# A change to a kernel

A Trainium2 kernel in raw Bass. Each change is traced through the code before it is run; then its result is given, and at the end why.

## The inputs

From the reference program:

~~~python
D_MODEL = 1024
BATCH = 1
SEQ = 512
DEPTH = 1
HEAD_DIM = 64
FOX_HEADS = 8
NSA_HEADS = 8
NSA_KV_HEADS = 2
CMP_BLOCK = 32
CMP_STRIDE = 16
CMP_HIDDEN = 256
SLC_BLOCK = 64
SLC_TOPK = 16
WINDOW = 512
Q_BLOCK = 128
N_GROUPS = 4
EXPERTS_PER_GROUP = 4
N_EXPERTS = N_GROUPS * EXPERTS_PER_GROUP
TOP_K_IN_GROUP = 2
D_EXPERT = 512
RMS_EPS = 1e-6
NEG_INF = -1e30
FORCE_SCORE = 1e4
FOX_W = FOX_HEADS * HEAD_DIM
NSA_W = NSA_HEADS * HEAD_DIM
NSA_KV_W = NSA_KV_HEADS * HEAD_DIM
IN_COLS = (FOX_W, FOX_W, FOX_W, FOX_HEADS,
           NSA_W, NSA_KV_W, NSA_KV_W, NSA_KV_W, NSA_KV_W, NSA_KV_W, NSA_KV_W, 3 * NSA_HEADS,
           D_MODEL, D_MODEL)
D_IN = sum(IN_COLS)
A_HEADS = 8
A_HEAD_DIM = 64
A_WIDTH = A_HEADS * A_HEAD_DIM
DECAY_LORA = 64
ICLR_LORA = 64
DECAY_SCALE = 0.6065306597
GN_EPS = 64e-5
B_HEADS = 8
QK_NOPE_DIM = 64
QK_ROPE_DIM = 32
V_HEAD_DIM = 64
Q_LORA_RANK = 256
KV_LORA_RANK = 128
B_WIDTH = B_HEADS * V_HEAD_DIM
ROPE_THETA = 10000.0
NORM_EPS = 1e-6
def setup_inputs(seed=0):
    out = dict(first_inputs(seed))
    for name, value in second_inputs(seed + 1).items():
        if name != "x":
            out[name + "_2"] = value
    return out
def setup_inputs(seed=0):
    import zlib
    import numpy as np
    out = dict(_drawn_inputs(seed))
    spreads = {}
    factors = {'fox_q_g': 6.794,
     'fox_k_g': 3.632,
     'nsa_q_g': 7.496,
     'nsa_k_g': 5.155,
     'b_router': 8.0,
     'b_gate_2': 23.002,
     'k_k_2': 47.704,
     'gn_bias_2': 57.281,
     'g_q_2': 8.0,
     'g_kv_2': 6.847,
     'w0_2': 3.307,
     'w_decay_up_2': 5.807,
     'w_iclr_up_2': 2.775,
     'k_a_2': 8.0,
     'gn_gain_2': 8.0}
    for name, (base, spread) in spreads.items():
        noise = np.random.default_rng([zlib.crc32(name.encode()), seed]).standard_normal(out[name].shape)
        drawn = base * np.exp(spread * noise) if base else spread * noise
        out[name] = __import__('jax').numpy.asarray(drawn.astype(out[name].dtype))
    for name, factor in factors.items():
        out[name] = (out[name] * factor).astype(out[name].dtype)
    return out
~~~

## The kernel

This version passes the check below. Parts that the changes do not touch are left out, as marked.

~~~python
from contextlib import ExitStack
import numpy as np
import concourse.bass as bass
from concourse import mybir
F32 = mybir.dt.float32
BF16 = mybir.dt.bfloat16
U32 = mybir.dt.uint32
I32 = mybir.dt.int32
ALU = mybir.AluOpType
ACT = mybir.ActivationFunctionType
AX = mybir.AxisListType
EPS = 1e-6
# ... lines 13 to 53 left out
    def __init__(self, eng, own):
        self.eng, self.own, self.n, self.seen = eng, own, 0, {}
    def wait_ge(self, sem, n):
        if self.seen.get(sem.name, 0) < n:
            self.eng.wait_ge(sem, n)
            self.seen[sem.name] = n
    def after(self):
        if self.n:
            self.eng.wait_ge(self.own, self.n)
    def chain(self, f):
        self.after()
        self.n += 1
        return f().then_inc(self.own, 1)
# ... lines 67 to 70 left out
    def __init__(self, banks, rings, full, empty):
        self.banks, self.rings, self.sfull, self.sfree = banks, rings, full, empty
        self.at = {r: 0 for r in rings}
        self.uses = [0] * len(banks)
        self.table = {}
    def take(self, pe, ring, key):
        b = self.rings[ring][self.at[ring] % len(self.rings[ring])]
        self.at[ring] += 1
        assert key not in self.table, key
        self.uses[b] += 1
        self.table[key] = (b, self.uses[b])
        if self.uses[b] > 1:
            pe.wait_ge(self.sfree[b], self.uses[b] - 1)
        return self.banks[b]
    def ap(self, key):
        return self.banks[self.table[key][0]]
    def full(self, key):
        return self.sfull[self.table[key][0]]
    def free(self, key):
        return self.sfree[self.table[key][0]]
    def filled(self, key):
        b, u = self.table[key]
        return self.sfull[b], u
    def drained(self, key):
        b, u = self.table[key]
        return self.sfree[b], u
class Weights:
    def __init__(self, slots, sems):
        self.slots, self.sems, self.count = slots, sems, [0] * len(slots)
        self.table, self.before, self.held, self.ends, self.n = {}, {}, {}, {}, 0
# ... lines 101 to 104 left out
        self.before[name], self.held[s] = self.held.get(s), name
        v = self.slots[s][:, 0:k * cols].rearrange("p (k n) -> p k n", n=cols)
        self.table[name] = (s, v, self.count[s])
    def ap(self, name):
        return self.table[name][1]
    def sem(self, name):
        return self.sems[self.table[name][0]]
    def loaded(self, name):
        return self.sem(name), self.table[name][2]
    def last(self, name, key):
        self.ends[name] = key
    def old(self, name):
        return self.ends[self.before[name]] if self.before[name] else None
class Hand:
    def __init__(self, sem):
        self.sem, self.n = sem, 0
# ... lines 121 to 123 left out
def weave(first, second, take=1, of=1):
    a, b = True, True
    n = 0
    while a or b:
        if a:
            a = next(first, None) is not None
        n += 1
        if b and (n * take % of < take or not a):
            b = next(second, None) is not None
# ... lines 133 to 139 left out
    for _ in steps(items, *stages):
        pass
def after_steps(n, g):
    for _ in range(n):
        yield 1
    yield from g
class Place:
    def __init__(self, t, n, at=0):
        self.t, self.n, self.at = t, n, at
# ... lines 149 to 162 left out
def flat(ap):
    return ap.rearrange("p a b -> p (a b)")
def wcols(w, c0, n, rows=1024):
    return w[0:rows, c0:c0 + n].rearrange("(k p) n -> p k n", p=128)
def build(nc, a, coff, out, xs_dram, ys_dram):
    with ExitStack() as ctx:
        sem = lambda name: ctx.enter_context(nc.semaphore(name))
        pt, vt, st, gt = nc.tensor, nc.vector, nc.scalar, nc.gpsimd
        pe = Eng(nc.tensor, sem("tensor_own"))
        ve = Eng(nc.vector, sem("vector_own"))
        ac = Eng(nc.scalar, sem("scalar_own"))
        po = Eng(nc.gpsimd, sem("gpsimd_own"))
        sy = Eng(nc.sync, sem("sync_own"))
        ncst = sum(v[1] for v in coff.values())
        sb = lambda name, shape, dt=F32: ctx.enter_context(nc.sbuf_tensor(name, shape, dt))
        cst = sb("cst", [128, ncst])
        C = {k: cst[:, o:o + n] for k, (o, n) in coff.items()}
        ident = C["ident"]
# ... lines 181 to 183 left out
        X = sb("X", [128, 4, 1024])
        HT = sb("HT", [128, 8, 512])
        NW = 3
        CAP, OV = 96, 10
# ... lines 188 to 191 left out
        PT = sb("PT", [128, 96])
        BR = sb("BR", [128, 28])
        SM = sb("SM", [128, 1024])
        ARN = 29050
        AR = sb("AR", [128, ARN])
        banks = [ctx.enter_context(nc.psum_tensor(f"pb{i}", [128, 512], F32))[:, :] for i in range(8)]
        P = Psum(banks, {"S": (0, 1, 2), "T": (3, 4, 5), "O": (6, 7)},
                 [sem(f"bank{i}_full") for i in range(8)], [sem(f"bank{i}_free") for i in range(8)])
# ... lines 200 to 223 left out
        s_z = sem("zeros_written")
# ... lines 225 to 256 left out
        s_keep = sem("rows_kept")
# ... lines 258 to 265 left out
        s_feat = sem("features_ready")
        s_sig2 = sem("sigmoids2_ready")
        s_ob = sem("gated_heads_ready")
        s_za = sem("first_gates_ready")
        s_tanh = sem("decay_tanh_ready")
# ... lines 271 to 275 left out
        s_rk = sem("receptance_products_ready")
# ... lines 277 to 284 left out
        s_td = sem("inverses_stored")
# ... lines 286 to 291 stand in the diff
        s_out2 = sem("branch_rows_ready")
# ... lines 293 to 301 left out
        ALLT = range(4)
        mm = pt.matmul
        bar = {"n": 0}
        part = {}
# ... lines 306 to 310 left out
        def rstd_ve(dst, ss, n, m, y, s=1.0, eps=EPS, sem_out=None):
# ... lines 312 to 323 left out
        W = Weights([Wt[:, i, :] for i in range(NW)] + [AR[:, 4096 * i:4096 * i + 4096] for i in range(4)]
                    + [flat(HT), AR[:, 25344:25600]], s_wt)
# ... lines 326 to 340 left out
        W.n = 0
# ... lines 342 to 348 left out
        W.n = 0
# ... lines 350 to 364 left out
        def proj_pe(key, ring, lT, t, nk, w, c0, n):
            s = P.take(pe, ring, key)
            for k in range(nk):
                r = mm(s[:, 0:n], lT[:, k, t * 128:(t + 1) * 128], w[:, k, c0:c0 + n], start=k == 0, stop=k == nk - 1)
            r.then_inc(P.full(key), 1)
# ... lines 370 to 421 left out
            vt.tensor_copy(identb[:, :], C["ident"])
            vt.tensor_scalar(nidentb[:, :], C["ident"], -1.0, None, ALU.mult)
# ... lines 424 to 429 left out
        class Norm:
            def __init__(self, tag, n, gcol, at, junk_at=None, to=HT):
                scr = Place(AR, ARN, at)
                self.tag, self.n, self.gcol, self.to = tag, n, gcol, to
                self.buf = scr.take(2, 1024)
                if junk_at is not None:
                    scr = Place(AR, ARN, junk_at)
                self.junk = scr.take(1024)
                self.ss, self.rs, self.m, self.y = (scr.take(4) for _ in range(4))
# ... lines 439 to 468 left out
            def turned(self, t, e):
                e.wait_ge(*P.drained(("norm", self.tag, t, 0)))
                e.wait_ge(*P.drained(("norm", self.tag, t, 1)))
        class HeadTurn:
            def __init__(self, scr, nh):
                self.sq = [scr.take(nh * 64) for _ in range(2)]
                self.u = [scr.take(512) for _ in range(2)]
                self.nh, self.twice = nh, 8 // nh
                self.sm = [small.take(nh) for _ in range(4)]
                self.na = self.nv = self.np = 0
# ... lines 479 to 519 left out
            def __init__(self, scr, place):
                self.sc = [scr.take(2, 512) for _ in range(3)]
                self.pT = [scr.take(2, 512) for _ in range(2)]
                self.R = scr.take(512)
                self.nm = {i: place.take(8) for i in order_i}
                self.rs = {i: place.take(8) for i in order_i}
                self.ri = [place.take(8) for _ in range(2)]
# ... lines 527 to 641 left out
        def turn4_pe(key, src, n, ring="T"):
# ... lines 643 to 651 left out
        ar = Place(AR, ARN)
# ... lines 653 to 1085 left out
            def __init__(self, tag, n, n_left, names, sums, firsts, after):
                self.tag, self.n, self.nl, self.names, self.after = tag, n, n_left, names, after
                self.S1, self.S2, self.S4 = sums[0:3]
                self.T1, self.T2, self.T4 = sums[3:6]
                self.p1 = firsts
                self.b11, self.b21 = W.ap(names[0])[:, 0:4, :], W.ap(names[0])[:, 4:8, :]
                self.b12, self.b22 = W.ap(names[1])[:, 0:4, :], W.ap(names[1])[:, 4:8, :]
            def key(self, bank, i):
                return (self.tag, bank, i)
            def part(self, j, i):
                return s_part, 8 * self.n + 2 * j + i + 1
            def first(self, i):
                return s_first, 2 * self.n + i + 1
            def read(self, j, i):
                return s_sum7, 6 * self.n + 2 * j + i + 1
            def left(self, j):
                return s_left, 4 * self.nl + j
            def right(self, j):
                return s_right, 4 * self.n + j
# ... lines 1105 to 1126 left out
                def product(bank, l, r, go_on=False):
                    for k in range(4):
                        m = mm(bank, l[:, k, :], r[:, k, :], start=k == 0 and not go_on, stop=k == 3,
                               skip_group_check=go_on)
                    return m
# ... lines 1132 to 1176 left out
            def first_ac(self, i, before):
                ac.wait_ge(*self.part(0, i))
                if before is not None:
                    ac.wait_ge(*P.drained(before.key("y", i)))
                st.copy(self.p1[i], P.ap(self.key("x", i))).then_inc(s_first, 1)
# ... lines 1182 to 1184 left out
        ar = Place(AR, ARN, 3 * 4096)
# ... lines 1186 to 1280 left out
        small.at = smark
# ... lines 1282 to 1558 left out
        ar = Place(AR, ARN, 4 * 4096)
# ... lines 1560 to 1853 left out
        ar = Place(AR, ARN)
        oA = ar.take(4, 512)
# ... lines 1856 to 1868 left out
        norm3 = Norm("n3", 2, 16, 20000)
# ... lines 1870 to 1936 left out
        def rope_ve(dst, src, t, nh, u, sem_out=None):
# ... lines 1938 to 2064 left out
        small2 = Place(SM, 992)
# ... lines 2066 to 2076 left out
        def mla_att_ve():
            def fin(i, key, R):
# ... lines 2079 to 2084 left out
                vt.tensor_tensor(o, o, szT[:, :, i * 128:(i + 1) * 128], ALU.mult).then_inc(s_ob, 1)
# ... lines 2086 to 2090 left out
        ar = Place(AR, ARN, base2)
        rT, kaT, vT, cumT, aT, beT, alT = (ar.take(4, 512) for _ in range(7))
# ... lines 2093 to 2099 stand in the diff
        tail_at = ar.at
# ... lines 2101 to 2124 stand in the diff
            for k in range(8):
                r = mm(s, W.ap(name)[:, k, c0:c0 + 128], HT[:, k, :], start=k == 0, stop=k == 7)
# ... lines 2127 to 2239 stand in the diff
                    ac.wait_ge(s_knm, n - 1)
                st.activation(bufs[n % 2], alT[:, n, :], ACT.Square).then_inc(s_ksq, 1)
            def exponents(n):
                c_ = scs[n % 2]
                ac.wait_ge(s_dec, n + 1)
# ... lines 2245 to 2297 stand in the diff
            ve.chain(lambda: vt.tensor_tensor(q8, m_, y_, ALU.mult))
            ve.chain(lambda: vt.tensor_tensor(q8, q8, y_, ALU.mult))
# ... lines 2300 to 2309 stand in the diff
                for j in range(2):
                    ve.wait_ge(*P.drained(("lora", n, j)))
# ... lines 2312 to 2324 stand in the diff
                ve.after()
# ... lines 2326 to 2334 stand in the diff
                vt.tensor_copy(dend[:, n, :], cumT[:, n, :].rearrange("p (c q) -> p c q", q=32)[:, :, 31])
# ... lines 2336 to 2354 stand in the diff
# ... lines 2355 to 2357 left out
            ve.chain(lambda: vt.memset(flat(Tp)[:, 0:1024:33], 1.0))
        vTM = aT
        xp = Place(X[:, :, :].rearrange("p a b -> p (a b)"), 4096)
# ... lines 2361 to 2365 left out
        Lc, TTc = vp.take(4, 256), vp.take(4, 256)
# ... lines 2367 to 2378 left out
        obp = Place(flat(oB), 2048)
        gnb = obp.take(1024)
        bgr = [obp.take(512) for _ in range(2)]
        mx = Place(AR, ARN, tail_at).take(4, 1024)
        oAT = oBT
        bgate = a["b_gate_2"].unsqueeze(0)
# ... lines 2385 to 2396 stand in the diff
# ... lines 2397 to 2401 left out
        def inverse_sy():
            for hp in range(2):
                sy.wait_ge(*P.drained(("L", hp)))
            nc.sync.dma_start(Ld.rearrange("(t p) f -> p t f", p=128), Lc).then_inc(s_ld, 16)
# ... lines 2406 to 2414 left out
        def inverse_ve():
            ve.wait_ge(s_lp, 128)
            for t0, t1 in rows_of:
                for t in range(t0, t1):
# ... lines 2419 to 2423 left out
                    vt.reduce_sum(Tp[:, 0:t, t], tm, AX.X).then_inc(s_inv, 1)
                yield 1
# ... lines 2426 to 2431 stand in the diff
                s = {i: P.take(pe, "T", ("r", 4 * t + i)) for i in group}
                for j, (l, x) in enumerate(((beTM, Zt), (kaTM, vTM))):
                    for n, hp in heads2:
                        for i in group:
                            q, h = slice(32 * i, 32 * i + 32), 2 * n + hp
# ... lines 2437 to 2441 left out
            for t in ALLT:
# ... lines 2443 to 2450 left out
                for n in range(4):
                    for i in range(4):
                        for j, x in enumerate((alT, rT)):
                            for hp in range(2):
                                k0, c0 = 128 * t + 32 * i, 64 * n + 32 * j
# ... lines 2456 to 2519 left out
                for l, x, w_ in ((RBt, Zt, 0), (AKRK, vTM, 1)):
                    for h in range(8):
                        for i in range(4):
                            q = slice(32 * i, 32 * i + 32)
                            lhs = l[q, h, 32:64] if w_ else l[q, h, q]
# ... lines 2525 to 2529 left out
                for i in range(4):
# ... lines 2531 to 2541 left out
                    if i == 3:
                        pe.wait_ge(*P.drained(("q", t)))
                        for n, hp in heads2:
                            k = slice(64 * hp, 64 * hp + 64)
                            for j in range(4):
                                if 4 * t + j > 0:
                                    q = slice(32 * j, 32 * j + 32)
                                    r = mm(y[hp][q, 64 * n:64 * n + 64], Qt[k, n, q],
                                           Rs[(4 * t + j - 1) % 5][k, n, :], start=False, stop=True, skip_group_check=True)
# ... lines 2551 to 2555 left out
# ... lines 2556 to 2562 stand in the diff
                d4 = drow[:, :, 4 * t:4 * t + 4]
                cs = slice(t * 128, (t + 1) * 128)
# ... lines 2565 to 2577 left out
                gt.tensor_tensor(Qt.rearrange("p n (i q) -> p n i q", q=32),
                                 rT[:, :, cs].rearrange("p n (i q) -> p n i q", q=32), bc(d4, 32),
                                 ALU.mult).then_inc(s_pre, 1)
                for i in range(4):
# ... lines 2582 to 2590 stand in the diff
                    if t > 0:
                        ac.wait_ge(*P.filled(("r", 4 * t - 1)))
                    st.copy(d_, P.ap((nm_, t))).then_inc(P.free((nm_, t)), 1)
# ... lines 2594 to 2598 left out
                st.copy(Bt[:, :, 0:64], v8(P.ap(("al", t)))).then_inc(P.free(("al", t)), 1)
                ac.wait_ge(*P.filled(("akv", t)))
                st.copy(Bt[:, :, 64:128], v8(P.ap(("akv", t)))).then_inc(P.free(("akv", t)), 1)
# ... lines 2602 to 2615 left out
                for i in range(4):
                    b = 4 * t + i
                    if b < 15:
                        ac.wait_ge(*P.filled(("r", b)))
                        st.copy(Rs[b % 5], P.ap(("r", b))[:, 0:256].rearrange("p (n v) -> p n v", v=64)).then_inc(
# ... lines 2621 to 2636 left out
# ... lines 2637 to 2646 stand in the diff
# ... lines 2647 to 2649 left out
                    vt.tensor_tensor(AKRK.rearrange("p (n two) t -> p n two t", two=2)[:, :, hp, :],
                                     P.ap(("akrk", t, hp))[:, 0:256].rearrange("p (n t) -> p n t", t=64),
                                     mid(C["mask32"], 4), ALU.mult).then_inc(P.free(("akrk", t, hp)), 1)
                for hp in range(2):
                    ve.wait_ge(*P.filled(("rb", t, hp)))
                    vt.tensor_tensor(RBt.rearrange("p (n two) t -> p n two t", two=2)[:, :, hp, :],
                                     P.ap(("rb", t, hp)).rearrange("p (n t) -> p n t", t=128),
                                     mid(C["tri32"], 4), ALU.mult).then_inc(P.free(("rb", t, hp)), 1)
# ... lines 2658 to 2725 left out
        def dense_pe(ended):
# ... lines 2727 to 2758 left out
        def dense_ac(ended):
# ... lines 2760 to 2804 left out
        def dense_ve(ended):
# ... lines 2806 to 2942 left out
        def sync_first():
# ... lines 2944 to 2965 left out
            turned = ("mt", uitems[-1])
# ... lines 2967 to 2975 left out
        def tensor_second():
            latent_norm_pe()
            mla_pe()
# ... lines 2979 to 2985 stand in the diff
            mla_ac()
# ... lines 2987 to 2993 stand in the diff
            mla_ve()
# ... lines 2995 to 3005 stand in the diff
        def sync_second():
# ... lines 3007 to 3014 left out
            sy.wait_ge(*P.filled(W.old("lora")))
            nc.sync.dma_start(wl[0:64, :], a["w_decay_up_2"]).then_inc(W.sem("lora"), 16)
            nc.sync.dma_start(wl[64:128, :], a["w_iclr_up_2"]).then_inc(W.sem("lora"), 16)
# ... lines 3018 to 3062 left out
    for key, arr in arrays.items():
# ... lines 3064 to 3070 left out
~~~

## The check

Each version is built for the chip and then run in the instruction-level simulator with its race detector on. The run must end, and the outputs must be finite and agree with the reference within bounds. A version can fail by a data race, a semaphore race, a deadlock, NaN or inf, wrong values, a read of memory that it has not written, or a refusal by the build. The simulator fills memory that was never written with NaN and refuses most reads of bytes that still belong to an earlier tile.

## Change 1, to the kernel above

~~~diff
--- before.py
+++ after.py
@@ -286,6 +286,12 @@
         s_tt = sem("inverses_loaded")
         s_alp = sem("decayed_keys_ready")
         s_app = sem("decays_applied")
+        s_left2 = sem("token_sums_ready")
+        s_right2 = sem("feature_weight_sums_ready")
+        s_part2 = sem("feature_products_ready")
+        s_first2 = sem("first_feature_products_copied")
+        s_sum2 = sem("feature_sums_ready")
+        s_dia = sem("receptance_sums_ready")
         s_drow = sem("block_decays_ready")
         s_pre = sem("decayed_receptances_ready")
         s_yc = sem("centred_rows_ready")
@@ -2093,7 +2099,8 @@
         ar.take(2048)
         wa = ar.take(512)
         mis_at = ar.at
-        raw = [ar.take(513) for _ in range(2)]
+        p1s, p5s2 = ar.take(2, 256), ar.take(2, 256)
+        ar.take(2)
         dif = [ar.take(512) for _ in range(2)]
         bufs = [ar.take(512) for _ in range(2)]
         dia = ar.take(4, 8)
@@ -2101,24 +2108,25 @@
         nrm = ar.take(3, 512)
         res = ar.take(512)
         scs = [ar.take(512) for _ in range(2)]
-        sel = small2.take(4, 2)
+        sel = small2.take(4, 8)
         dmid, dend, drow = small2.take(4, 16), small2.take(4, 16), small2.take(4, 16)
         hs8 = C["hs8"].rearrange("p (n h) -> p n h", h=8)
         hb8 = C["hb8"].rearrange("p (n q) -> p n q", q=128)
         m_, y_, q8 = nrm[0:8, 0, :], nrm[0:8, 1, :], nrm[0:8, 2, :]
         wl = W.ap("lora")[:, 0, :]
-        feat_order = [12, 4, 5, 6, 7, 0, 8, 1, 9, 2, 10, 3, 11]
+        feat_order = [12, 4, 5, 6, 7, 0, 1, 2, 3, 8, 9, 10, 11]
         feat_at = {n: i for i, n in enumerate(feat_order)}
         feat_to = {12: wa}
         for n in range(4):
             feat_to[n], feat_to[4 + n], feat_to[8 + n] = rT[:, n, :], kaT[:, n, :], vT[:, n, :]
-        def rwkv_zero_po():
-            po.wait_ge(s_ob, 4)
-            gt.memset(raw[0][:, 0:1], 0.0).then_inc(s_z, 1)
-            gt.memset(raw[1][:, 0:1], 0.0).then_inc(s_z, 1)
+        def feature_sums_po():
+            token_sums_po()
+            keys7.right_po()
             po.chain(lambda: gt.memset(res, 1.0))
             po.after()
             gt.memset(res.rearrange("p (c q) -> p c q", q=32)[:, :, 0:1], 0.0).then_inc(s_z, 1)
+            for u in units[1:]:
+                u.right_po()
         def feature_pe(name, c0, n):
             pe.wait_ge(*W.loaded(name))
             s = P.take(pe, "S", ("feat", n))
@@ -2127,113 +2135,251 @@
             r.then_inc(P.full(("feat", n)), 1)
             W.last(name, ("feat", n))
         def feature_ac(n):
+            ac.wait_ge(*P.filled(("feat", n)))
+            st.copy(feat_to[n], P.ap(("feat", n))).then_inc(P.free(("feat", n)), 1)
+        def shift_ve(n):
             i = feat_at[n]
-            ac.wait_ge(*P.filled(("feat", n)))
-            if i > 1:
-                ac.wait_ge(s_feat, i - 1)
-            st.copy(raw[i % 2][:, 1:513], P.ap(("feat", n))).then_inc(P.free(("feat", n)), 1)
-        def feature_ve(n):
-            i = feat_at[n]
-            b, d = raw[i % 2], dif[i % 2]
-            ve.wait_ge(s_z, 4)
-            ve.wait_ge(*P.drained(("feat", n)))
-            ve.chain(lambda: vt.tensor_tensor(d, b[:, 0:512], b[:, 1:513], ALU.subtract))
+            f, d = feat_to[n], dif[i % 2]
             ve.after()
-            vt.scalar_tensor_tensor(out=feat_to[n], in0=d, scalar=PT[:, 24 + n:25 + n], in1=b[:, 1:513],
-                                    op0=ALU.mult, op1=ALU.add).then_inc(s_feat, 1)
+            vt.tensor_scalar(d[:, 0:1], f[:, 0:1], -1.0, None, ALU.mult)
+            ve.chain(lambda: vt.tensor_tensor(d[:, 1:512], f[:, 0:511], f[:, 1:512], ALU.subtract))
+            ve.after()
+            vt.scalar_tensor_tensor(out=f, in0=d, scalar=PT[:, 24 + n:25 + n], in1=f, op0=ALU.mult,
+                                    op1=ALU.add).then_inc(s_feat, 1)
+        token_sums = [Place(flat(X[:, :, :]), 4096, 1024 * j).take(4, 256) for j in range(4)]
+        weight_sums = [Place(AR, ARN, at).take(4, 256) for at in (2048, 3072, 27170)]
+        p6s2 = Place(AR, ARN, 28194).take(2, 256)
+        dsb = flat(p6s2)[0:8, :]
+        class Quarters:
+            def __init__(self, tag, n, dst, by_rows, before):
+                self.tag, self.n, self.by_rows, self.before = tag, n, by_rows, before
+                w = W.ap(tag)
+                self.b11, self.b21, self.b12, self.b22 = (w[:, 4 * k:4 * k + 4, 256 * c:256 * c + 256]
+                                                          for c in range(2) for k in range(2))
+                lo, hi = slice(0, 256), slice(256, 512)
+                self.c11, self.c22 = dst[:, 0:2, lo], dst[:, 2:4, hi]
+                self.c12, self.c21 = dst[:, 2:4, lo], dst[:, 0:2, hi]
+                if by_rows:
+                    self.c12, self.c21 = self.c21, self.c12
+            def key(self, bank):
+                return (self.tag, bank)
+            def view(self, bank):
+                return P.ap(self.key(bank)).rearrange("p (i q) -> p i q", q=256)
+            def part(self, j):
+                return s_part2, 4 * self.n + j + 1
+            def first(self):
+                return s_first2, self.n + 1
+            def read(self, j):
+                return s_sum2, 3 * self.n + j + 1
+            def right(self, j):
+                return s_right2, 4 * self.n + j
+            def right_po(self):
+                t1, t2, t4 = weight_sums
+                b = self.before
+                po.wait_ge(*W.loaded(self.tag))
+                if b is not None:
+                    po.wait_ge(*b.part(1))
+                gt.tensor_tensor(t1, self.b12, self.b11, ALU.subtract).then_inc(s_right2, 1)
+                if b is not None:
+                    po.wait_ge(*b.part(2))
+                po.wait_ge(*self.right(1))
+                gt.tensor_tensor(t2, self.b22, t1, ALU.subtract).then_inc(s_right2, 1)
+                gt.tensor_tensor(self.b12, self.b22, self.b12, ALU.subtract).then_inc(s_right2, 1)
+                if b is None:
+                    po.wait_ge(s_ob, 4)
+                else:
+                    po.wait_ge(*P.filled(b.key("y")))
+                po.wait_ge(*self.right(2))
+                gt.tensor_tensor(t4, self.b21, t2, ALU.subtract).then_inc(s_right2, 1)
+            def product(self, bank, s, t, go_on=False):
+                for i in range(2):
+                    o, q = bank[:, 256 * i:256 * i + 256], slice(128 * i, 128 * i + 128)
+                    for k in range(4):
+                        lhs, rhs = (s[:, k, q], t[:, k, :]) if self.by_rows else (t[:, k, q], s[:, k, :])
+                        m = mm(o, lhs, rhs, start=i == k == 0 and not go_on, stop=k == 3, skip_group_check=True)
+                return m
+            def p1_pe(self):
+                pe.wait_ge(*W.loaded(self.tag))
+                self.product(P.take(pe, "S", self.key("x")), HT[:, 0:4, 0:256], self.b11).then_inc(s_part2, 1)
+            def p5_pe(self):
+                pe.wait_ge(s_left2, 1)
+                pe.wait_ge(*self.right(1))
+                self.product(P.take(pe, "S", self.key("z")), token_sums[0], weight_sums[0]).then_inc(s_part2, 1)
+            def p2_pe(self):
+                pe.wait_ge(*self.first())
+                self.product(P.ap(self.key("x")), HT[:, 4:8, 0:256], self.b21, True).then_inc(P.full(self.key("x")), 1)
+            def p6_pe(self):
+                pe.wait_ge(s_left2, 2)
+                pe.wait_ge(*self.right(2))
+                self.product(P.take(pe, "S", self.key("y")), token_sums[1], weight_sums[1]).then_inc(s_part2, 1)
+            def p3_pe(self):
+                pe.wait_ge(s_left2, 3)
+                pe.wait_ge(*self.read(0))
+                self.product(P.ap(self.key("z")), token_sums[3], self.b22, True).then_inc(P.full(self.key("z")), 1)
+            def p7_pe(self):
+                pe.wait_ge(s_left2, 4)
+                pe.wait_ge(*self.right(3))
+                pe.wait_ge(*self.read(1))
+                self.product(P.ap(self.key("y")), token_sums[2], self.b12, True).then_inc(s_part2, 1)
+            def p4_pe(self):
+                pe.wait_ge(*self.right(4))
+                pe.wait_ge(*self.read(2))
+                self.product(P.ap(self.key("y")), HT[:, 4:8, 256:512], weight_sums[2], True).then_inc(
+                    P.full(self.key("y")), 1)
+                W.last(self.tag, self.key("y"))
+            def first_ac(self):
+                if self.before is not None:
+                    ac.wait_ge(*P.drained(self.before.key("y")))
+                ac.wait_ge(*self.part(0))
+                st.copy(p1s, self.view("x")).then_inc(s_first2, 1)
+            def c11_ac(self):
+                ac.wait_ge(*P.filled(self.key("x")))
+                st.copy(self.c11, self.view("x")).then_inc(P.free(self.key("x")), 1)
+            def p5_ve(self):
+                ve.wait_ge(*self.first())
+                ve.wait_ge(*self.part(1))
+                vt.tensor_tensor(p5s2, self.view("z"), p1s, ALU.add).then_inc(s_sum2, 1)
+            def p6_ve(self):
+                ve.wait_ge(*self.part(2))
+                vt.tensor_tensor(p6s2, self.view("y"), p1s, ALU.add).then_inc(s_sum2, 1)
+            def c12_ve(self):
+                ve.wait_ge(*self.read(1))
+                ve.wait_ge(*P.filled(self.key("z")))
+                vt.tensor_tensor(self.c12, self.view("z"), p6s2, ALU.add).then_inc(P.free(self.key("z")), 1)
+            def c22_ve(self):
+                ve.wait_ge(*self.read(0))
+                ve.wait_ge(*self.part(3))
+                vt.tensor_tensor(self.c22, self.view("y"), p5s2, ALU.add).then_inc(s_sum2, 1)
+            def c21_ve(self):
+                ve.wait_ge(*P.filled(self.key("y")))
+                vt.tensor_tensor(self.c21, self.view("y"), p1s, ALU.add).then_inc(P.free(self.key("y")), 1)
+                ve.wait_ge(*self.read(2))
+                for bank in "xzy":
+                    ve.wait_ge(*P.drained(self.key(bank)))
+        units = []
+        for n, (tag, dst) in enumerate((("rk", kaT), ("rr", rT), ("rv", vT), ("z_a", oA))):
+            units.append(Quarters(tag, n, dst, tag == "z_a", units[-1] if units else None))
+        keys7, recs7, vals7, gate7a = units
+        def token_sums_po():
+            s1, s2, s3, s4 = token_sums
+            a11, a21, a12, a22 = HT[:, 0:4, 0:256], HT[:, 0:4, 256:512], HT[:, 4:8, 0:256], HT[:, 4:8, 256:512]
+            for t in ALLT:
+                norm3.turned(t, po)
+            po.wait_ge(s_keep, 16)
+            gt.tensor_tensor(s1, a21, a22, ALU.add).then_inc(s_left2, 1)
+            po.wait_ge(s_left2, 1)
+            gt.tensor_tensor(s2, s1, a11, ALU.subtract).then_inc(s_left2, 1)
+            po.wait_ge(s_left2, 2)
+            gt.tensor_tensor(s4, a12, s2, ALU.subtract).then_inc(s_left2, 1)
+            gt.tensor_tensor(s3, a11, a21, ALU.subtract).then_inc(s_left2, 1)
         def features_pe():
             feature_pe("wa", 0, 12)
-            for n in range(2):
-                feature_pe("rk", 128 * n, 4 + n)
-            pe.wait_ge(*W.loaded("lora"))
-            pe.wait_ge(s_tanh, 1)
-            for n in range(4):
+            def lora(n):
+                pe.wait_ge(*W.loaded("lora"))
+                pe.wait_ge(s_tanh, 1)
                 for j, p0 in enumerate((0, 64)):
                     s = P.take(pe, "O", ("lora", n, j))
                     mm(s, wl[p0:p0 + 64, n * 128:(n + 1) * 128], wa[p0:p0 + 64, :], start=True,
                        stop=True).then_inc(P.full(("lora", n, j)), 1)
-            W.last("lora", ("lora", 3, 1))
-            for n in range(2, 4):
-                feature_pe("rk", 128 * n, 4 + n)
-            feature_pe("rr", 0, 0)
-            s = P.take(pe, "O", "key_norms")
-            for n in range(4):
+                W.last("lora", ("lora", n, 1))
+            def key_norm(n):
+                s = P.take(pe, "O", "key_norms") if n == 0 else P.ap("key_norms")
                 pe.wait_ge(s_ksq, n + 1)
-                r = mm(s[0:8, :], hs8[:, n, :], bufs[n % 2], start=n == 0, stop=n == 3)
+                r = mm(s[0:8, :], hs8[:, n, :], bufs[n % 2], start=n == 0, stop=n == 3, skip_group_check=True)
                 r.then_inc(P.full("key_norms") if n == 3 else s_knm, 1)
-            def receptance(n):
-                feature_pe("rr", 128 * n, n)
-            def value(n):
-                feature_pe("rv", 128 * n, 8 + n)
             def key_scale(n):
                 pe.wait_ge(s_kiv, 1)
                 s = P.take(pe, "O", ("key_scale", n))
                 mm(s, hb8[0:8, n, :], y_, start=True, stop=True).then_inc(P.full(("key_scale", n)), 1)
-            def products(n):
-                pe.wait_ge(s_rk, n + 1)
-                s = P.take(pe, "T", ("dia", n))
-                for t in ALLT:
-                    r = mm(s[:, 2 * t:2 * t + 2], bufs[n % 2][:, t * 128:(t + 1) * 128], sel[:, n, :],
-                           start=True, stop=True)
-                r.then_inc(P.full(("dia", n)), 1)
-            def first_gate(t):
-                pe.wait_ge(*W.loaded("z_a"))
-                proj_pe(("za", t), "S", HT, t, 8, W.ap("z_a"), 0, 512)
-                W.last("z_a", ("za", t))
-            def turn_v(n):
+            k, r, v, z = units
+            k.p1_pe()
+            k.p5_pe()
+            k.p2_pe()
+            k.p6_pe()
+            k.p3_pe()
+            k.p7_pe()
+            lora(0)
+            k.p4_pe()
+            r.p1_pe()
+            lora(1)
+            r.p5_pe()
+            lora(2)
+            r.p2_pe()
+            lora(3)
+            r.p6_pe()
+            key_norm(0)
+            key_norm(1)
+            r.p3_pe()
+            key_norm(2)
+            key_norm(3)
+            r.p7_pe()
+            v.p1_pe()
+            r.p4_pe()
+            v.p5_pe()
+            v.p2_pe()
+            key_scale(0)
+            v.p6_pe()
+            key_scale(1)
+            v.p3_pe()
+            key_scale(2)
+            v.p7_pe()
+            key_scale(3)
+            z.p1_pe()
+            v.p4_pe()
+            z.p5_pe()
+            receptance_sums_pe(0)
+            z.p2_pe()
+            z.p6_pe()
+            receptance_sums_pe(1)
+            z.p3_pe()
+            z.p7_pe()
+            receptance_sums_pe(2)
+            z.p4_pe()
+        def receptance_sums_pe(n):
+            pe.wait_ge(s_rk, n + 1)
+            s = P.take(pe, "T", "dia") if n == 0 else P.ap("dia")
+            r = mm(s[0:8, :], sel[:, n, :], bufs[n % 2], start=n == 0, stop=n == 3, skip_group_check=True)
+            r.then_inc(P.full("dia") if n == 3 else s_dia, 1)
+        def turn_v_pe():
+            for n in range(4):
                 pe.wait_ge(s_feat, feat_at[8 + n] + 1)
                 s = P.take(pe, "T", ("vt", n))
                 for t in ALLT:
                     r = pt.transpose(s[:, t * 128:(t + 1) * 128], vT[:, n, t * 128:(t + 1) * 128], ident)
                 r.then_inc(P.full(("vt", n)), 1)
-            def block_products():
-                pe.wait_ge(s_app, 4)
-                s = [P.take(pe, "T", ("L", hp)) for hp in range(2)]
-                for t in ALLT:
-                    for n in range(4):
-                        for i in range(4):
-                            for hp in range(2):
-                                q, c0, h = slice(128 * t + 32 * i, 128 * t + 32 * i + 32), 128 * t + 32 * n, 64 * hp
-                                r = mm(s[hp][32 * i:32 * i + 32, c0:c0 + 32], alT[h:h + 64, n, q], beT[h:h + 64, n, q],
-                                       start=True, stop=True)
-                                if (t, n, i) == (3, 3, 3):
-                                    r.then_inc(P.full(("L", hp)), 1)
-            value(0)
-            receptance(1)
-            value(1)
-            key_scale(0)
-            receptance(2)
-            products(0)
-            value(2)
-            key_scale(1)
-            receptance(3)
-            products(1)
-            value(3)
-            key_scale(2)
-            first_gate(0)
-            products(2)
-            key_scale(3)
-            first_gate(1)
-            products(3)
-            first_gate(2)
+        def turn_v_ac():
+            ac.wait_ge(s_app, 4)
             for n in range(4):
-                turn_v(n)
-            block_products()
-            first_gate(3)
+                ac.wait_ge(*P.filled(("vt", n)))
+                st.copy(vTM[:, :, n * 128:(n + 1) * 128],
+                        P.ap(("vt", n)).rearrange("p (t c) -> p t c", c=128)).then_inc(P.free(("vt", n)), 1)
+        def block_products_pe():
+            pe.wait_ge(s_app, 4)
+            s = [P.take(pe, "T", ("L", hp)) for hp in range(2)]
+            for t in ALLT:
+                for n in range(4):
+                    for i in range(4):
+                        for hp in range(2):
+                            q, c0, h = slice(128 * t + 32 * i, 128 * t + 32 * i + 32), 128 * t + 32 * n, 64 * hp
+                            r = mm(s[hp][32 * i:32 * i + 32, c0:c0 + 32], alT[h:h + 64, n, q], beT[h:h + 64, n, q],
+                                   start=True, stop=True)
+                            if (t, n, i) == (3, 3, 3):
+                                r.then_inc(P.full(("L", hp)), 1)
+        def block_products_ac():
+            for hp in range(2):
+                ac.wait_ge(*P.filled(("L", hp)))
+                st.copy(Lc.rearrange("p t (n two s) -> p (t n) two s", two=2, s=32)[:, :, hp, :],
+                        P.ap(("L", hp)).rearrange("p (t s) -> p t s", s=32)).then_inc(P.free(("L", hp)), 1)
         def features_ac():
             ac.wait_ge(s_ob, 4)
             feature_ac(12)
             ac.wait_ge(s_feat, 1)
             st.activation(wa[0:64, :], wa[0:64, :], ACT.Tanh).then_inc(s_tanh, 1)
-            for n in range(2):
-                feature_ac(4 + n)
-            for n in range(4):
+            def lora(n):
                 for j, (col, d_) in enumerate(((37, cumT), (41, aT))):
                     ac.wait_ge(*P.filled(("lora", n, j)))
                     st.activation(d_[:, n, :], P.ap(("lora", n, j)), ACT.Sigmoid,
                                   bias=PT[:, col + n:col + n + 1]).then_inc(P.free(("lora", n, j)), 1)
-            for n in range(2, 4):
-                feature_ac(4 + n)
             def squares(n):
                 ac.wait_ge(s_key, n + 1)
                 if n > 1:
@@ -2245,53 +2391,55 @@
                 st.activation(aT[:, n, :], aT[:, n, :], ACT.Exp, scale=-DECAY)
                 st.activation(cumT[:, n, :], c_, ACT.Exp, scale=-DECAY)
                 st.activation(c_, c_, ACT.Exp, scale=DECAY).then_inc(s_exp, 1)
-            def first_gate(t):
-                ac.wait_ge(*P.filled(("za", t)))
-                st.copy(oA[:, t, :], P.ap(("za", t))).then_inc(P.free(("za", t)), 1)
+            k, r, v, z = units
+            k.first_ac()
+            k.c11_ac()
+            lora(0)
+            r.first_ac()
             squares(0)
+            lora(1)
             squares(1)
-            feature_ac(0)
+            lora(2)
+            r.c11_ac()
+            lora(3)
             squares(2)
             squares(3)
             ac.wait_ge(*P.drained("key_norms"))
             st.activation(y_, m_, ACT.Sqrt, scale=float(2.0 ** 40)).then_inc(s_krt, 1)
-            for n in (8, 1, 9, 2):
-                feature_ac(n)
+            v.first_ac()
+            v.c11_ac()
             exponents(0)
-            feature_ac(10)
-            feature_ac(3)
+            z.first_ac()
             exponents(1)
-            feature_ac(11)
-            first_gate(0)
+            z.c11_ac()
             exponents(2)
-            first_gate(1)
             exponents(3)
             st.activation(dmid, dmid, ACT.Exp, scale=-DECAY).then_inc(s_mid, 1)
-            first_gate(2)
-            ac.wait_ge(s_app, 4)
-            for n in range(4):
-                ac.wait_ge(*P.filled(("vt", n)))
-                st.copy(vTM[:, :, n * 128:(n + 1) * 128],
-                        P.ap(("vt", n)).rearrange("p (t c) -> p t c", c=128)).then_inc(P.free(("vt", n)), 1)
-            for hp in range(2):
-                ac.wait_ge(*P.filled(("L", hp)))
-                st.copy(Lc.rearrange("p t (n two s) -> p (t n) two s", two=2, s=32)[:, :, hp, :],
-                        P.ap(("L", hp)).rearrange("p (t s) -> p t s", s=32)).then_inc(P.free(("L", hp)), 1)
-            first_gate(3)
-            for t in ALLT:
-                ac.wait_ge(*P.drained(("za", t)))
+            for bank in "xzy":
+                ac.wait_ge(*P.drained(z.key(bank)))
+            ac.wait_ge(*z.read(2))
             st.activation(oA, oA, ACT.Silu).then_inc(s_za, 1)
         def features_ve():
-            feature_ve(12)
+            k, r, v, z = units
+            ve.wait_ge(*P.drained(("feat", 12)))
+            shift_ve(12)
             for n in range(4):
-                vt.tensor_scalar(sel[:, n, :], C["hsel"], PT[:, 53 + n:54 + n], None, ALU.mult)
+                vt.tensor_scalar(sel[:, n, :], hs8[:, n, :], PT[:, 53 + n:54 + n], None, ALU.mult)
+            k.p5_ve()
+            k.p6_ve()
+            k.c12_ve()
+            k.c22_ve()
+            k.c21_ve()
             for n in range(4):
-                feature_ve(4 + n)
+                shift_ve(4 + n)
                 ve.wait_ge(s_feat, feat_at[4 + n] + 1)
                 vt.tensor_scalar(alT[:, n, :], kaT[:, n, :], PT[:, 45 + n:46 + n], None, ALU.mult).then_inc(s_key, 1)
-            feature_ve(0)
+            r.p5_ve()
+            r.p6_ve()
+            r.c12_ve()
             ve.wait_ge(*P.filled("key_norms"))
             vt.tensor_scalar(m_, P.ap("key_norms")[0:8, :], 1e-24, None, ALU.max).then_inc(P.free("key_norms"), 1)
+            r.c22_ve()
             ve.wait_ge(s_krt, 1)
             ve.chain(lambda: vt.reciprocal(y_, y_))
             ve.chain(lambda: vt.tensor_scalar(y_, y_, float(2.0 ** 20), None, ALU.mult))
@@ -2300,10 +2448,9 @@
             ve.chain(lambda: vt.tensor_scalar(q8, q8, -0.5, 1.5, ALU.mult, ALU.add))
             ve.after()
             vt.tensor_tensor(y_, y_, q8, ALU.mult).then_inc(s_kiv, 1)
-            def chain(n):
-                kn, be, k_, r_, cm_ = alT[:, n, :], beT[:, n, :], kaT[:, n, :], rT[:, n, :], cumT[:, n, :]
-                b, c_ = bufs[n % 2], scs[n % 2]
-                c4 = c_.rearrange("p (c q) -> p c q", q=32)
+            def keys(n):
+                kn, be, k_ = alT[:, n, :], beT[:, n, :], kaT[:, n, :]
+                b = bufs[n % 2]
                 ve.wait_ge(s_key, n + 1)
                 ve.wait_ge(*P.filled(("key_scale", n)))
                 vt.tensor_tensor(kn, P.ap(("key_scale", n)), kn, ALU.mult).then_inc(P.free(("key_scale", n)), 1)
@@ -2312,13 +2459,17 @@
                 ve.wait_ge(*P.drained(("key_scale", n)))
                 ve.chain(lambda: vt.tensor_tensor(be, kn, aT[:, n, :], ALU.mult))
                 if n > 1:
-                    ve.wait_ge(*P.filled(("dia", n - 2)))
+                    ve.wait_ge(s_dia, n - 1)
                 ve.chain(lambda: vt.tensor_scalar(b, aT[:, n, :], 1.0, PT[:, 49 + n:50 + n], ALU.subtract, ALU.mult))
                 ve.chain(lambda: vt.scalar_tensor_tensor(out=k_, in0=b, scalar=1.0, in1=k_, op0=ALU.add, op1=ALU.mult))
+            def decays(n):
+                k_, r_, cm_ = kaT[:, n, :], rT[:, n, :], cumT[:, n, :]
+                b, c_ = bufs[n % 2], scs[n % 2]
+                c4 = c_.rearrange("p (c q) -> p c q", q=32)
                 ve.wait_ge(s_feat, feat_at[n] + 1)
                 ve.after()
                 vt.tensor_tensor(b, r_, k_, ALU.mult).then_inc(s_rk, 1)
-                ve.wait_ge(s_z, 5)
+                ve.wait_ge(s_z, 3)
                 ve.chain(lambda: vt.tensor_tensor_scan(c_, res, cm_, 0.0, ALU.mult, ALU.add))
                 ve.chain(lambda: vt.tensor_copy(dmid[:, n, :], c4[:, :, 15]))
                 ve.chain(lambda: vt.tensor_tensor(c4, c4, bc(dmid[:, n, :], 32), ALU.subtract))
@@ -2326,9 +2477,9 @@
                 vt.tensor_tensor(aT[:, n, :], c_, cm_, ALU.subtract).then_inc(s_dec, 1)
             def apply(n):
                 c_ = scs[n % 2]
-                ve.wait_ge(*P.filled(("dia", n)))
-                vt.tensor_copy(dia[:, :, 2 * n:2 * n + 2], P.ap(("dia", n))[:, 0:8].rearrange(
-                    "p (t c) -> p t c", c=2)).then_inc(P.free(("dia", n)), 1)
+                ve.wait_ge(s_rk, n + 1)
+                if n < 3:
+                    ve.wait_ge(s_dia, n + 1)
                 ve.wait_ge(s_exp, n + 1)
                 vt.scalar_tensor_tensor(out=alT[:, n, :], in0=alT[:, n, :], scalar=-1.0, in1=aT[:, n, :],
                                         op0=ALU.mult, op1=ALU.mult)
@@ -2336,19 +2487,35 @@
                 vt.tensor_tensor(rT[:, n, :], rT[:, n, :], cumT[:, n, :], ALU.mult)
                 vt.tensor_tensor(beT[:, n, :], beT[:, n, :], c_, ALU.mult)
                 vt.tensor_tensor(kaT[:, n, :], kaT[:, n, :], c_, ALU.mult).then_inc(s_app, 1)
-            for n in (8, 1, 9):
-                feature_ve(n)
-            chain(0)
-            feature_ve(2)
+            r.c21_ve()
+            shift_ve(0)
+            v.p5_ve()
+            for n in range(1, 4):
+                shift_ve(n)
+            keys(0)
+            v.p6_ve()
+            decays(0)
+            v.c12_ve()
+            keys(1)
+            v.c22_ve()
+            decays(1)
             apply(0)
-            feature_ve(10)
-            chain(1)
-            feature_ve(3)
+            v.c21_ve()
+            shift_ve(8)
+            z.p5_ve()
+            shift_ve(9)
+            keys(2)
+            shift_ve(10)
+            shift_ve(11)
+            z.p6_ve()
+            decays(2)
+            z.c12_ve()
             apply(1)
-            feature_ve(11)
-            chain(2)
+            z.c22_ve()
+            keys(3)
+            z.c21_ve()
+            decays(3)
             apply(2)
-            chain(3)
             apply(3)
             ve.wait_ge(s_mid, 1)
             ve.wait_ge(s_app, 4)
@@ -2385,12 +2552,14 @@
         v8 = lambda x: x.rearrange("p (h d) -> p h d", d=64)
         mu8, va8, rs8c, m8, y8 = (small2.take(8) for _ in range(5))
         rows_of = [(1, 10), (10, 14), (14, 17), (17, 19), (19, 21), (21, 23)] + [(t, t + 1) for t in range(23, 32)]
-        load_steps, store_steps = 2, 4
+        lead_steps, load_steps, store_steps = 4, 2, 4
         heads2 = [(n, hp) for n in range(4) for hp in range(2)]
         Ld = ys_dram[0:128, :].rearrange("(u p) (x f) -> (u p x) f", p=32, f=256)
         Td = ys_dram[128:256, :].rearrange("(u p) (x f) -> (u p x) f", p=32, f=256)
         blocks_of = lambda d, h: d.rearrange("(c t) (h s) -> h c t s", t=32, s=32)[h]
         def chunk_start_po():
+            for bank in "xzy":
+                po.wait_ge(*P.filled(units[-1].key(bank)))
             gt.dma_start(gnb[:, 0:512], a["gn_gain_2"].unsqueeze(0).to_broadcast([128, 512])).then_inc(s_gn, 16)
             gt.dma_start(gnb[:, 512:1024], a["gn_bias_2"].unsqueeze(0).to_broadcast([128, 512])).then_inc(s_gn, 16)
             for c in range(2):
@@ -2426,6 +2595,18 @@
         def chunks_pe(ended):
             def ch(x, n, hp, k0, k1):
                 return x[64 * hp:64 * hp + 64, n, k0:k1]
+            for _ in range(lead_steps):
+                yield 1
+            receptance_sums_pe(3)
+            turn_v_pe()
+            yield 1
+            block_products_pe()
+            yield 1
+            pe.wait_ge(*P.drained("dia"))
+            s = P.take(pe, "T", "diT")
+            for t in ALLT:
+                r = pt.transpose(s[:, 8 * t:8 * t + 8], dsb[:, t * 128:(t + 1) * 128], ident[0:8, 0:8])
+            r.then_inc(P.full("diT"), 1)
             for _ in range(load_steps + len(rows_of)):
                 yield 1
             def own(t, group):
@@ -2556,7 +2737,6 @@
                 ended[t] = True
                 yield 1
         def chunks_po():
-            po.wait_ge(s_keep, 16)
             po.wait_ge(s_app, 4)
             po.wait_ge(s_drow, 1)
             for t in ALLT:
@@ -2582,9 +2762,19 @@
                     gt.tensor_tensor(Mt[:, i], mid(C["eye64"], 4), bc(drow[:, :, 4 * t + i], 64),
                                      ALU.mult).then_inc(s_pre, 1)
         def chunks_ac(ended):
+            for _ in range(lead_steps):
+                yield 1
+            ac.wait_ge(*P.filled("dia"))
+            ac.wait_ge(*P.drained(units[-1].key("z")))
+            st.copy(dsb, P.ap("dia")[0:8, :]).then_inc(P.free("dia"), 1)
+            turn_v_ac()
+            yield 1
+            block_products_ac()
+            yield 1
             for _ in range(load_steps + len(rows_of)):
                 yield 1
-            ac.wait_ge(s_keep, 16)
+            for bank in "xzy":
+                ac.wait_ge(*P.filled(units[-1].key(bank)))
             for t in ALLT:
                 for nm_, d_ in (("be", beTM), ("ka", kaTM)):
                     ac.wait_ge(*P.filled((nm_, t)))
@@ -2637,10 +2827,13 @@
                 ended[t] = True
                 yield 1
         def chunks_ve(ended):
+            for _ in range(lead_steps + 2):
+                yield 1
             for _ in range(load_steps):
                 yield 1
+            ve.wait_ge(*P.filled("diT"))
+            vt.tensor_copy(dia, P.ap("diT")[:, 0:32].rearrange("p (t h) -> p t h", h=8)).then_inc(P.free("diT"), 1)
             yield from inverse_ve()
-            ve.wait_ge(s_keep, 16)
             for t in ALLT:
                 yield 1
                 for hp in range(2):
@@ -2979,7 +3172,7 @@
             mla_att_pe()
             features_pe()
             ended = {}
-            weave(dense_pe(ended), chunks_pe(ended), 5, 7)
+            weave(dense_pe(ended), chunks_pe(ended), 3, 4)
             last_pe()
         def scalar_second():
             latent_norm_ac()
@@ -2987,7 +3180,7 @@
             mla_att_ac()
             features_ac()
             ended = {}
-            weave(dense_ac(ended), chunks_ac(ended), 5, 7)
+            weave(dense_ac(ended), chunks_ac(ended), 3, 4)
             last_ac()
         def vector_second():
             latent_norm_ve()
@@ -2995,11 +3188,11 @@
             mla_att_ve()
             features_ve()
             ended = {}
-            weave(dense_ve(ended), chunks_ve(ended), 5, 7)
+            weave(dense_ve(ended), chunks_ve(ended), 3, 4)
             last_ve()
         def gpsimd_second():
             add_rows_po()
-            rwkv_zero_po()
+            feature_sums_po()
             chunk_start_po()
             chunks_po()
             last_po()
~~~

### Trace

1. Hunks in order.
 - Semaphores: six added.
 - AR layout: the two `raw` buffers (1026 floats) become `p1s`, `p5s2` and a 2-float gap. `sel` grows to (4, 8).
 - Order and zeros: `feat_order` changes, `rwkv_zero_po` becomes `feature_sums_po`.
 - Projections: rk, rr, rv and z_a become seven-product `Quarters` units, with sums in X and AR.
 - `dia` becomes one accumulated [8, 512] PSUM group, copied to `dsb` and transposed.
 - Value transposes and L products move into the weave behind `lead_steps`. `s_keep` waits are removed, new `filled` waits are added, and the ratio goes from 5,7 to 3,4.

2. Space. `p1s` 512 + `p5s2` 512 + 2 = 1026, so later addresses do not move. From `base2` the takes are 14336+2048+512+1026+1024+1024+32+1536+512+1024 = 23074. If `base2` is 4096 the end is 27170, exactly where `weight_sums[2]` starts. It runs to 28194, and `p6s2` runs to 28706, below 29050. `mx` starts 3072 floats earlier, at 24098, and ends at 28194, so it misses `dsb`. The value of `base2` is in omitted code.

3. Is the algebra right? The generator has c outer and k inner, giving b11, b21, b12, b22 in that order.
 - Sums: s1=A21+A22, s2=s1-A11, s4=A12-s2, s3=A11-A21. t1=B12-B11, t2=B22-t1, b12 becomes B22-B12, t4=B21-t2 (negated).
 - x = P1+P2 is C11. z holds P5+P3, and adding P6+P1 gives C12. y holds P6+P7, and adding P5+P1 gives C22. y after the negated P4, plus P1, gives C21.
 - Without `by_rows`, C12 goes to feature chunks 2:4 and tokens 0:256. With it, the destinations are swapped for token rows. All four quadrants are correct.

4. PSUM flags: `start=i == k == 0 and not go_on` gives one start per group. The PSUM page of the Trainium skill says this clears bits over the whole bank, so i=1 overwrites its clear columns. `go_on` products find every bit set and accumulate. Each key takes one full (p2, p3 or p4) and one free (c11, c12 or c21), so bank counts stay one per use.

5. Could a partial sum be read while PE writes it? p2 waits for `first`, p3 for `read(0)`, p7 for `read(1)`, p4 for `read(2)`. `s_part2` order is p1, p5, p6, p7, so k gives 1..4, r 5..8 and z 13..16. v.p1 precedes r.p4, but r.p4 does not increment that semaphore. `s_sum2` gets p5, p6, c22: 1,2,3, then 4,5,6. The numbers agree.

6. Reused sums. The next t1 waits `b.part(1)`, t2 waits `b.part(2)`, t4 waits `P.filled(b.key("y"))`. In-place b12 follows `self.right(1)`, which covers t1's read. `p1s` is rewritten only after y is drained. `c21_ve` waits for c22 and all three drains before `p5s2` and `p6s2` are reused or the features are shifted.

7. First writes to shared places. X is written after `norm3.turned` and `s_keep` 16. t4, `res` and the AC scratch follow `s_ob` 4. t1 and t2, at 2048 and 3072, do not wait for `s_ob`. Whether MLA still uses those bytes depends on omitted lines; nothing printed shows such a use.

8. The shift: `d[:, 0:1]` is -f[0] and the rest is f[t-1]-f[t], equal to the old zero-padded difference. The in-place result waits for the chained subtraction through `ve.after()`. The order 12, 4..7, 0..3, 8..11 matches `feat_order`. `s_z` loses two increments, and the wait falls from 5 to 3.

9. Deadlock, early part. PE lora(1) needs AC lora(0), which precedes r.first. AC squares(0) needs VE shift(4), after k.c21, whose k.p4 precedes PE lora(1). AC r.c11 needs r.p2, already before lora(3) on PE. key_norm(0) needs lora(3) drained. squares(2) needs key_norm(0), and key_norm(2) then follows squares(2). VE r.p5 and r.p6 unblock r.p3 and r.p7. No cycle closes.

10. Middle and end. key_scale(2) needs keys(0), which VE does before v.p6. key_scale(3) needs keys(1). AC z.first needs v.c21, behind apply(0), which needs receptance_sums_pe(0) (PE does it before z.p2) and exponents(0) (AC does it before z.first). apply(1) needs sums(1) and exponents(1), both reachable. z.c21 needs z.p4, behind sums(2), whose `s_rk` 3 comes from decays(2), earlier. apply(3) needs no `s_dia` 4, so the postponed sums(3) does not block it.

11. That omission deserves a second look: `s_app` 4 no longer says PE has read `bufs[1]` for n=3. AC waits filled("dia") before its chunk work, and VE waits filled("diT"), which is later. GpSimd waits for the z banks, `s_app` and `s_drow` before its first chunk write. If the Pool buffer of that first write lay over `bufs[1]`, that would race. Its place stands in the omitted allocation lines, as does Tp's. X and token sums are covered: the z waits order PE's last reads of them.

12. `dia`. sel[:, n, :] is [128,8], the output [8,512], with start only at n=0. Keys(2) waits `s_dia` 1, keys(3) waits 2, protecting `bufs`. hs8 sums squares for the norms, so it selects heads with unit weight. dsb reuses p6s2 after z is drained and dia is filled. The transpose takes [8,128] with an 8x8 identity into [128,8] per t; t=3 fills columns 24:32, read as (t h).

13. Weave. PE, AC and VE spend 4+2 steps before load steps. T uses are dia, vt0..3, L0, L1, diT. vt2 returns to dia's bank, which AC drains before the vt copies. diT is drained on VE after load steps. Dense T-ring takes during the lead, if any, are omitted. `chunk_start_po` waits all z banks before loading `gnb` over the weight sums.

14. Weighing: algebra, counts, bank handoffs and the step order all hold. The riskiest new access is PE's late read of `bufs[1]`, against Pool chunk writes. AC and VE are closed by filled("dia") and filled("diT"), but Pool rests on unseen placement. The early t1/t2 writes are the second residual risk. No printed line shows a failure, so the forecast is a pass, with a data race as the main alternative.

Verdict before the run: it passes the check (chance of passing: 66 in 100).

### Result

The version passed the check. It also gave the right result on a Trainium2 chip.

## Why change 1 passed

A near version deadlocked:

~~~text
DeadlockException: Deadlock detected!
simulate(): machine quiescent with 23 timeline(s) still parked — deadlock:
  core 0 I-10707: parked on SemWait { wait: SyncWait { sync_type: semaphore, id: 110, ant_name: Some("bank5_full"), wait_mode: sem_ge_imm, wait_value: Some(93), wait_reg: None }, receive_overhead_ns: 8 }
  core 0 I-11571: parked on SemWait { wait: SyncWait { sync_type: semaphore, id: 112, ant_name: Some("bank7_full"), wait_mode: sem_ge_imm, wait_value: Some(37), wait_reg: None }, receive_overhead_ns: 7 }
[cut]
~~~

From that version to this one:

~~~diff
--- before.py
+++ after.py
@@ -293,5 +293,4 @@
         s_sum2 = sem("feature_sums_ready")
         s_dia = sem("receptance_sums_ready")
-        s_dsb = sem("receptance_sums_copied")
         s_drow = sem("block_decays_ready")
         s_pre = sem("decayed_receptances_ready")
@@ -2198,5 +2197,5 @@
                     for k in range(4):
                         lhs, rhs = (s[:, k, q], t[:, k, :]) if self.by_rows else (t[:, k, q], s[:, k, :])
-                        m = mm(o, lhs, rhs, start=k == 0 and not go_on, stop=k == 3, skip_group_check=go_on)
+                        m = mm(o, lhs, rhs, start=i == k == 0 and not go_on, stop=k == 3, skip_group_check=True)
                 return m
             def p1_pe(self):
@@ -2604,5 +2603,5 @@
             block_products_pe()
             yield 1
-            pe.wait_ge(s_dsb, 1)
+            pe.wait_ge(*P.drained("dia"))
             s = P.take(pe, "T", "diT")
             for t in ALLT:
@@ -2766,9 +2765,9 @@
             for _ in range(lead_steps):
                 yield 1
+            ac.wait_ge(*P.filled("dia"))
+            ac.wait_ge(*P.drained(units[-1].key("z")))
+            st.copy(dsb, P.ap("dia")[0:8, :]).then_inc(P.free("dia"), 1)
             turn_v_ac()
             yield 1
-            ac.wait_ge(*P.filled("dia"))
-            ac.wait_ge(*P.drained(units[-1].key("z")))
-            st.copy(dsb, P.ap("dia")[0:8, :]).then_inc(s_dsb, 1)
             block_products_ac()
             yield 1
~~~

The tightest place is the T ring at `dia`. `take` waits for `self.uses[b] - 1` drains, so every key needs one full and one free. `dia` holds one bank from `receptance_sums_pe(0)` until AC's copy, which follows the fourth product. Counting printed takes, vt0 and vt1 use the other two banks and vt2 returns to `dia`'s. This rule comes from the code. The version keeps it with `st.copy(dsb, P.ap("dia")[0:8, :]).then_inc(P.free("dia"), 1)`, placed ahead of `turn_v_ac()`.

In the near version the copy incremented only `s_dsb`, so the `sfree` count that vt2's `take` needs was never reached. It also stood after `turn_v_ac()`, which waits for all four vt fulls. Moving the increment alone would still leave AC waiting for vt2 and PE for `dia`'s drain (not run). The message shows waits for `bank5_full` 93, a T bank, and `bank7_full` 37, an O bank. Likely these are waiters behind the stopped PE. The printed part names neither engine nor the free wait.

The start flag also changed. With `start=k == 0`, the i=1 half clears the whole bank's bits, by the PSUM page, and the next `go_on` product would overwrite the i=0 half. That gives wrong values, not this deadlock (not run alone). `start=i == k == 0` prevents it.

The trace in hindsight. Step 13 decided it: "vt2 returns to dia's bank, which AC drains before the vt copies". Step 4 closed the start-flag risk as well. The recount gives 23074 floats, ends at 27170 and 28706, a 3072 gap, and `s_part2` 13..16 for z. Steps 2, 7, 11 and 13 rest partly on left-out lines: `base2`, MLA's use of the t1/t2 bytes, Pool buffer places and waits, and dense takes. In the simulator the pass settles the doubts on early t1/t2 writes, the late read of `bufs[1]` and ring order. The separate chip run gave the right result, but does not prove every ordering.

To carry over. When a PSUM key in a ring is held across several products, count the takes until its bank returns. Check that its drain increments that bank's free semaphore, and comes before any wait on the same engine that needs the returning key.
